# Input front layout, opening indexer-query pipeline, padded hi/lo operand tiles and tail transpose order

A Trainium2 kernel in Tile, reviewed for correctness before it was run.

## The reference

~~~python
import jax, jax.numpy as jnp
from jax import lax
import numpy as np
D_MODEL = 1024
BATCH = 1
SEQ = 256
DEPTH = 1
N_META = 16
N_HEADS = 8
HEAD_DIM = 128
ATTN_WIDTH = N_HEADS * HEAD_DIM
N_IDX_HEADS = 8
IDX_DIM = 64
TOPK_MAX = 256
CONV_WIDTH = D_MODEL
CONV_K = 3
D_FF = ((8 * D_MODEL // 3 + 255) // 256) * 256
Q_BLOCK = 128
EPS = 1e-6
IDX_SCALE = (N_IDX_HEADS ** -0.5) * (IDX_DIM ** -0.5)
_PROJ_SIZES = [ATTN_WIDTH, ATTN_WIDTH, ATTN_WIDTH,
               N_IDX_HEADS * IDX_DIM, IDX_DIM, N_IDX_HEADS,
               CONV_WIDTH, CONV_WIDTH, CONV_WIDTH,
               D_MODEL, D_MODEL]
PROJ_WIDTH = int(sum(_PROJ_SIZES))
PROJ_SPLITS = [int(s) for s in np.cumsum(_PROJ_SIZES)[:-1]]
kernel_name = "hybrid_dsa_shortconv_gated_block"
def rmsnorm(x, g):
    xf = x.astype(jnp.float32)
    y = xf * lax.rsqrt(jnp.mean(xf * xf, axis=-1, keepdims=True) + EPS)
    return (y * g.astype(jnp.float32)).astype(x.dtype)
def dsa_attention(q, k, v, q_idx, k_idx, w_idx):
    b, l = q.shape[0], q.shape[1]
    topk = min(TOPK_MAX, l // 4)
    n_blk = -(-l // Q_BLOCK)
    lp = n_blk * Q_BLOCK
    def pad(a):
        return jnp.pad(a, [(0, 0), (0, lp - l)] + [(0, 0)] * (a.ndim - 2))
    q, k, v, q_idx, k_idx, w_idx = (pad(a) for a in (q, k, v, q_idx, k_idx, w_idx))
    key_pos = jnp.arange(lp)
    def to_blocks(a):
        return jnp.moveaxis(a.reshape((b, n_blk, Q_BLOCK) + a.shape[2:]), 1, 0)
    def one_block(args):
        q_b, qi_b, w_b, start = args
        q_pos = start + jnp.arange(Q_BLOCK)
        visible = key_pos[None, :] <= q_pos[:, None]
        rel = jax.nn.relu(jnp.einsum('bthd,bsd->bths', qi_b, k_idx).astype(jnp.float32))
        score = jnp.einsum('bths,bth->bts', rel, w_b.astype(jnp.float32) * IDX_SCALE)
        score = jnp.where(visible[None], score, -jnp.inf)
        _, sel = lax.top_k(score, topk)
        k_sel = jax.vmap(lambda kb, ib: kb[ib])(k, sel)
        v_sel = jax.vmap(lambda vb, ib: vb[ib])(v, sel)
        valid = sel <= q_pos[None, :, None]
        logits = jnp.einsum('bthd,btkhd->bthk', q_b, k_sel).astype(jnp.float32) * (HEAD_DIM ** -0.5)
        logits = jnp.where(valid[:, :, None, :], logits, -jnp.inf)
        p = jax.nn.softmax(logits, axis=-1).astype(v_sel.dtype)
        return jnp.einsum('bthk,btkhd->bthd', p, v_sel)
    starts = jnp.arange(n_blk) * Q_BLOCK
    out = lax.map(one_block, (to_blocks(q), to_blocks(q_idx), to_blocks(w_idx), starts))
    out = jnp.moveaxis(out, 0, 1).reshape(b, lp, N_HEADS, HEAD_DIM)
    return out[:, :l]
def short_conv(u, w):
    return lax.conv_general_dilated(
        u, w[:, None, :].astype(u.dtype), window_strides=(1,), padding=[(CONV_K - 1, 0)],
        dimension_numbers=('NWC', 'WIO', 'NWC'), feature_group_count=u.shape[-1])
def setup_inputs(seed: int = 0) -> dict:
    key = jax.random.key(seed)
    ks = jax.random.split(key, 16)
    f32 = jnp.float32
    nrm = lambda k, shape, scale: (jax.random.normal(k, shape, f32) * scale)
    gain = lambda k: 1.0 + 0.02 * jax.random.normal(k, (DEPTH, D_MODEL), f32)
    return {
        "x": nrm(ks[0], (BATCH, SEQ, D_MODEL), 1.0),
        "meta_tokens": nrm(ks[1], (N_META, D_MODEL), 1.0),
        "norm_mix_g": gain(ks[2]),
        "w_in": nrm(ks[3], (DEPTH, D_MODEL, PROJ_WIDTH), D_MODEL ** -0.5),
        "w_attn_out": nrm(ks[4], (DEPTH, ATTN_WIDTH, D_MODEL), ATTN_WIDTH ** -0.5),
        "conv_w": nrm(ks[5], (DEPTH, CONV_K, CONV_WIDTH), CONV_K ** -0.5),
        "w_conv_out": nrm(ks[6], (DEPTH, CONV_WIDTH, D_MODEL), CONV_WIDTH ** -0.5),
        "w_out": nrm(ks[7], (DEPTH, D_MODEL, D_MODEL), D_MODEL ** -0.5),
        "norm_ffn_g": gain(ks[8]),
        "w_gate": nrm(ks[9], (DEPTH, D_MODEL, D_FF), D_MODEL ** -0.5),
        "w_up": nrm(ks[10], (DEPTH, D_MODEL, D_FF), D_MODEL ** -0.5),
        "w_down": nrm(ks[11], (DEPTH, D_FF, D_MODEL), D_FF ** -0.5),
        "norm_final_g": 1.0 + 0.02 * jax.random.normal(ks[12], (D_MODEL,), f32),
    }
def reference(x, meta_tokens, norm_mix_g, w_in, w_attn_out, conv_w, w_conv_out, w_out,
              norm_ffn_g, w_gate, w_up, w_down, norm_final_g):
    b = x.shape[0]
    meta = jnp.broadcast_to(meta_tokens[None].astype(x.dtype), (b, N_META, x.shape[-1]))
    h = jnp.concatenate([meta, x], axis=1)
    l = h.shape[1]
    for i in range(DEPTH):
        a = rmsnorm(h, norm_mix_g[i])
        proj = a @ w_in[i]
        q, k, v, qi, ki, wi, cu, cb, cc, ga, gb = jnp.split(proj, PROJ_SPLITS, axis=-1)
        y_attn = dsa_attention(q.reshape(b, l, N_HEADS, HEAD_DIM),
                               k.reshape(b, l, N_HEADS, HEAD_DIM),
                               v.reshape(b, l, N_HEADS, HEAD_DIM),
                               qi.reshape(b, l, N_IDX_HEADS, IDX_DIM), ki, wi)
        y_attn = y_attn.reshape(b, l, ATTN_WIDTH) @ w_attn_out[i]
        y_conv = (cb * short_conv(cc * cu, conv_w[i])) @ w_conv_out[i]
        mixed = jax.nn.sigmoid(ga) * y_attn + jax.nn.sigmoid(gb) * y_conv
        h = h + mixed @ w_out[i]
        f = rmsnorm(h, norm_ffn_g[i])
        h = h + (jax.nn.silu(f @ w_gate[i]) * (f @ w_up[i])) @ w_down[i]
    out = rmsnorm(h, norm_final_g)
    return out[:, N_META:]
_drawn_inputs = setup_inputs
def setup_inputs(seed=0):
    import zlib
    import numpy as np
    out = dict(_drawn_inputs(seed))
    spreads = {}
    factors = {'norm_ffn_g': 4.514, 'norm_final_g': 2.888}
    for name, (base, spread) in spreads.items():
        noise = np.random.default_rng([zlib.crc32(name.encode()), seed]).standard_normal(out[name].shape)
        drawn = base * np.exp(spread * noise) if base else spread * noise
        out[name] = __import__('jax').numpy.asarray(drawn.astype(out[name].dtype))
    for name, factor in factors.items():
        out[name] = (out[name] * factor).astype(out[name].dtype)
    return out
~~~

## The kernel before

This version passed the check below.

~~~python
from contextlib import ExitStack
import numpy as np
import concourse.bacc as bacc
import concourse.bass as bass
import concourse.tile as tile
from concourse import mybir
from concourse.bass_utils import run_bass_kernel_spmd
from concourse.masks import make_identity
F32 = mybir.dt.float32
R = mybir.dt.float32r
AF = mybir.ActivationFunctionType
OP = mybir.AluOpType
P = 128
D = 1024
KT = D // P
S = 256
META = 16
L = S + META
H = 8
HD = 128
NI = 8
DI = 64
TOPK = min(256, L // 4)
FF = 2816
NF = FF // P
EPS = 1e-6
IDX_SCALE = (NI ** -0.5) * (DI ** -0.5)
SCALE = HD ** -0.5
NEG = -3e38
BIAS = -1e30
SEEN = (P + META, L)
OFF = (0, P + META)
RAW = 7
HIS = 7
LOS = 6
AHEAD = 4
WARM = 4
QI = 4
WQ = QI * P
WIDE = WQ + L + 8
FIRST = [(1, 2), (2, 3), (3, 4), (4, 6), (6, 8)]
def unit_order():
    units = [("qi", j) for j in range(QI)] + [("ki", 0)]
    for j in range(KT):
        units += [("cc", j), ("cu", j), ("cb", j)]
    for h in range(H):
        units += [("k", h), ("q", h), ("v", h)]
    units += [("ga", 0), ("gb", 0), ("co", 0), ("ga", 1), ("gb", 1), ("co", 1), ("ao", 0), ("ao", 1)]
    for j in range(2, KT):
        units += [("ga", j), ("gb", j), ("co", j), ("ao", j)]
    units += [("wo", j) for j in range(KT)]
    for j in range(NF):
        units += [("gate", j), ("up", j)]
    units += [("down", j) for j in range(NF)]
    return units
UNITS = unit_order()
def program(nc, tc, front, by_token, weights, out):
    ctx = ExitStack()
    pool = lambda name, bufs: ctx.enter_context(tc.tile_pool(name=name, bufs=bufs))
    one = pool("one", 1)
    two = pool("two", 2)
    three = pool("three", 3)
    ring = pool("ring", 12)
    raws = pool("raws", RAW - QI)
    his = pool("his", HIS)
    los = pool("los", LOS)
    acc = ctx.enter_context(tc.tile_pool(name="acc", bufs=4, space=bass.MemoryType.PSUM))
    misc = ctx.enter_context(tc.tile_pool(name="misc", bufs=4, space=bass.MemoryType.PSUM))
    ctx.enter_context(tc.manual_schedule())
    act = nc.scalar.activation
    mm = nc.tensor.matmul
    V = nc.vector
    G = nc.gpsimd
    def bank():
        return acc.tile([P, 512], F32, name="acc")
    def side():
        return misc.tile([P, 512], F32, name="misc")
    def temp(n=L):
        t = ring.tile([P, L], F32, name="temp")
        return t[:, 0:n]
    class Pair:
        def __init__(self, where, shape, name):
            self.hi = where.tile(shape, R, name=name + "_hi")
            self.lo = where.tile(shape, R, name=name + "_lo")
    class Twin:
        def __init__(self, where, n, name):
            self.both = where.tile([P, KT, 2, n], R, name=name)
            self.hi, self.lo = self.both[:, :, 0], self.both[:, :, 1]
        def pair(self, k, c0):
            return self.both[:, k, :, c0:c0 + S]
        def high(self, k, c0):
            return self.hi[:, k, c0:c0 + S]
    class Apart:
        def __init__(self, where, name):
            self.both = where.tile([P, 2, KT, S], R, name=name)
            self.hi, self.lo = self.both[:, 0], self.both[:, 1]
        def pair(self, k, c0):
            return self.both[:, :, k]
        def high(self, k, c0):
            return self.hi[:, k]
    class Quarters:
        def __init__(self, where, name):
            self.both = where.tile([P, KT, 4, P + META // 2], R, name=name)
            self.hi, self.lo = self.both[:, :, 0:2, 0:P], self.both[:, :, 2:4, 0:P]
        def pair(self, k, c0):
            return self.both[:, k, :, 0:P]
        def high(self, k, c0):
            return self.hi[:, k]
    in_two = lambda w: w.rearrange("p (e c) -> p e c", e=2)
    raw = {}
    high = {}
    got = {}
    state = {"dma": 0, "hi": 0, "lo": 0}
    pending = []
    def flush():
        while pending:
            pending.pop(0)()
    def split(hi, lo, src, now=False):
        act(hi, src, AF.Copy)
        low = lambda: V.tensor_sub(lo, src, hi.bitcast(F32))
        if now:
            low()
        else:
            pending.append(low)
    def load_to(n):
        while state["dma"] < min(n, len(UNITS)):
            i = state["dma"]
            slot = i % RAW
            if slot < QI:
                raw[i] = strips[:, 2 * slot:2 * slot + 2]
            else:
                raw[i] = raws.tile([P, 2, WQ], F32, name="raw")
            nc.sync.dma_start(raw[i], weights[i - QI].rearrange("p (e c) -> p e c", e=2))
            state["dma"] += 1
    def high_to(n):
        while state["hi"] < min(n, len(UNITS)):
            i = state["hi"]
            high[i] = his.tile([P, D], R, name="whi")
            act(in_two(high[i]), raw[i], AF.Copy)
            state["hi"] += 1
    def split_to(n):
        high_to(n)
        while state["lo"] < min(n, len(UNITS)):
            i = state["lo"]
            lo = los.tile([P, D], R, name="wlo")
            V.tensor_sub(in_two(lo), raw.pop(i), in_two(high[i].bitcast(F32)))
            got[i] = (high.pop(i), lo)
            state["lo"] += 1
            load_to(i + 1 + RAW)
    def ahead(i):
        n = min(AHEAD, i - QI)
        split_to(i + 1 + n)
        high_to(i + 2 + n)
        flush()
    ones = one.tile([P, 1], F32, name="ones")
    V.memset(ones, 1.0)
    act(temp(1), ones, AF.Copy)
    stacks = [(one.tile([64 + META, P], R, name=f"vm{b}"), one.tile([64 + META, S], R, name=f"pm{b}")) for b in range(2)]
    half = one.tile([P, 3], F32, name="half")
    V.memset(half, -0.5)
    first_in = one.tile([P, KT, WIDE], F32, name="front")
    half_q = WQ // 2
    for c in (slice(half_q, WIDE), slice(0, half_q)):
        nc.sync.dma_start(first_in[:, 0, c], front[:, 0, c])
    for a, b in FIRST:
        nc.sync.dma_start(first_in[:, a:b], front[:, a:b])
    strips = first_in[:, :, 0:WQ]
    h_all = first_in[:, :, WQ:WQ + L]
    hT = h_all[:, :, META:L]
    g_mix, g_ffn, g_fin, cw = ([first_in[:, k, WQ + L + i:WQ + L + i + n] for k in range(KT)]
                               for i, n in ((0, 1), (1, 1), (2, 1), (3, 3)))
    zeros = temp(S)
    G.memset(zeros, 0.0)
    for pair in stacks:
        for t in pair:
            act(t, zeros[0:64 + META, 0:t.shape[1]], AF.Copy)
    state["dma"] = QI
    load_to(QI + 2)
    x_all = one.tile([P, 3, D], F32, name="big0")
    nc.sync.dma_start(x_all[0:META, 2], by_token[0:META])
    for t in range(2):
        nc.sync.dma_start(x_all[:, t], by_token[META + t * P:META + t * P + P])
    load_to(RAW)
    mean = one.tile([P, 3], F32, name="mean")
    steep = one.tile([P, 2, 2], F32, name="steep")
    V.memset(mean, 1.0)
    ident = one.tile([P, P], F32, name="ident")
    make_identity(nc, ident)
    def warm(n):
        o = bank()
        for _ in range(n):
            mm(o[:, 0:S], nc.const_aps.tensor(1.0, [P, P], F32), nc.const_aps.tensor(1.0, [P, S], F32), start=True, stop=True)
    ALL = [(0, META), (META, P), (META + P, P)]
    B = [(0, P), (P, P)]
    def token_sums(parts, groups, where=bank):
        o = [where() for _ in groups]
        for t, (c0, n) in enumerate(groups):
            for i, sq in enumerate(parts):
                mm(o[t][0:n, 0:1], sq[:, c0:c0 + n], ones, start=i == 0, stop=i == len(parts) - 1)
        return o
    def inverse_rms(o, r):
        V.tensor_scalar(r, o[:, 0:1], 1.0 / D, EPS, op0=OP.mult, op1=OP.add)
        G.tensor_tensor(r, r, half[:, 0:1], OP.pow)
    def spread(r, groups, where=side):
        o = where()
        for i, (c0, n) in enumerate(groups):
            nc.tensor.transpose(o[:, c0:c0 + n], r[0:n, i:i + 1].to_broadcast([n, P]), ident[0:n, 0:n])
        return o
    uT = Twin(one, L, "aT")
    rstd = one.tile([P, L], F32, name="rstd")
    rstd2 = one.tile([P, L], F32, name="rstd2")
    def three_passes(o, wh, wl, xh, xl, first, last):
        mm(o, wh, xh, start=first, stop=False)
        mm(o, wh, xl, start=False, stop=False)
        mm(o, wl, xh, start=False, stop=last)
    def narrow(i, src, c0=0, midway=None):
        n = src.hi.shape[2]
        o = bank()[:, 0:n - c0]
        hi, lo = got.pop(i)
        w = lambda k: slice(k * P, k * P + P)
        for k in range(KT):
            if midway and k == KT // 2:
                midway()
            xh, xl = src.hi[:, k, c0:n], src.lo[:, k, c0:n]
            three_passes(o, hi[:, w(k)], lo[:, w(k)], xh, xl, k == 0, k == KT - 1)
        return o
    def halves(o):
        return o.rearrange("p (h c) -> p h c", h=2)
    def accumulate(h, o):
        V.tensor_tensor(h, h, o[:, 0:S], OP.add)
        if o.shape[1] > S:
            V.tensor_tensor(h, h, o[:, S:2 * S], OP.add)
    def total(o):
        t = temp(S)
        act(t, o[:, S:2 * S], AF.Copy)
        V.tensor_tensor(t, o[:, 0:S], t, OP.add)
        return t
    def into(o, x):
        return o.rearrange("p (h c) -> p h c", h=x.shape[1]) if len(x.shape) == 3 else o
    def wide_high(o, w, src, k, c0, **kw):
        x = src.pair(k, c0)
        mm(into(o, x), w, x, **kw)
    def wide_low(o, w, src, k, c0, **kw):
        x = src.high(k, c0)
        mm(into(o[:, 0:S], x), w, x, **kw)
    def product(i, src, c0=0, midway=None):
        o = bank()
        hi, lo = got.pop(i)
        w = lambda k: slice(k * P, k * P + P)
        for k in range(KT - 1):
            if midway and k == KT // 2:
                midway()
            wide_high(o, hi[:, w(k)], src, k, c0, start=k == 0, stop=False)
            wide_low(o, lo[:, w(k)], src, k, c0, start=False, stop=False)
        k = KT - 1
        wide_low(o, lo[:, w(k)], src, k, c0, start=False, stop=False)
        wide_high(o, hi[:, w(k)], src, k, c0, start=False, stop=True)
        return o
    bias = one.tile([P, OFF[1] + L], F32, name="bias")
    qi = one.tile([P, NI, S], R, name="big2")
    scratch = one.tile([P, 2, OFF[1] + L], F32, name="scratch")
    sc, work = scratch[:, 0], scratch[:, 1]
    wsc = one.tile([P, 2, NI], F32, name="wsc")
    ki = Pair(one, [P, L], "ki")
    def indexer_keys(o):
        k = temp(L)[0:DI]
        V.tensor_tensor(k, o[0:DI], rstd[0:DI], OP.mult)
        act(ki.hi[0:DI], k, AF.Copy)
        act(ki.hi[DI:P], k, AF.Copy)
        V.tensor_sub(ki.lo[0:DI], k, ki.hi[0:DI].bitcast(F32))
        act(ki.lo[DI:P], ki.lo[0:DI].bitcast(F32), AF.Copy)
        wT = temp(S)
        rows = slice(DI, DI + NI)
        V.scalar_tensor_tensor(wT[rows], o[rows, META:L], IDX_SCALE, rstd2[rows, META:L], op0=OP.mult, op1=OP.mult)
        return wT[rows]
    def indexer_weights(wT):
        rows = slice(DI, DI + NI)
        o = side()
        for t in range(2):
            nc.tensor.transpose(o[:, t * NI:t * NI + NI], wT[:, t * P:t * P + P], ident[rows, rows])
        V.tensor_copy(wsc.rearrange("p t n -> p (t n)"), o[:, 0:2 * NI])
    def indexer_queries(o, j):
        rows = [(slice(e * DI, e * DI + DI), slice(DI - e * DI, P - e * DI)) for e in range(2)]
        for e, (mine, other) in enumerate(rows):
            act(qi[mine, 2 * j + e], o[mine, 0:S], AF.Copy)
        for e, (mine, other) in enumerate(rows):
            V.tensor_sub(qi[other, 2 * j + e], o[mine, 0:S], qi[mine, 2 * j + e].bitcast(F32))
    def scores(t, head):
        n = SEEN[t]
        o = side()
        c = slice(t * P, t * P + P)
        mm(o[:, 0:n], qi[:, head, c], ki.hi[:, 0:n], start=True, stop=False)
        mm(o[:, 0:n], qi[:, head, c], ki.lo[:, 0:n], start=False, stop=True)
        r = temp(n)
        act(r, o[:, 0:n], AF.Relu)
        s = sc[:, OFF[t]:OFF[t] + n]
        w = wsc[:, t, head:head + 1]
        if head == 0:
            V.tensor_scalar(s, r, w, None, op0=OP.mult)
        else:
            V.scalar_tensor_tensor(s, r, w, s, op0=OP.mult, op1=OP.add)
    def causal(t):
        s = sc[:, OFF[t] + SEEN[t] - P:OFF[t] + SEEN[t]]
        G.affine_select(s, s, [[-1, P]], OP.is_ge, NEG, base=0, channel_multiplier=1)
    def topk_steps(t):
        cols = slice(OFF[t], OFF[t] + SEEN[t])
        s, w, b = sc[:, cols], work[:, cols], bias[:, cols]
        rounds = -(-TOPK // 8)
        cur = s
        for i in range(rounds):
            m8 = ring.tile([P, 8], F32, name="m8")
            V.max(m8, cur)
            left = TOPK - i * 8
            if left < 8:
                V.memset(m8[:, left:8], NEG)
            V.match_replace(w, m8, cur, NEG)
            cur = w
            yield
        V.tensor_tensor(b, w, s, OP.is_equal)
        act(b, b, AF.Copy, scale=BIAS)
        yield
    keep = {}
    def later(tag):
        if tag not in keep:
            keep[tag] = Apart(one, tag)
        return keep[tag]
    yT = lambda: later("big0")
    attn = lambda: later("big1")
    mix = lambda: later("big2")
    steps = []
    tasks = [(t, head) for t in range(2) for head in range(NI)]
    def conv_gate(o):
        t = temp(S + 2)
        act(t, o, AF.Copy)
        G.tensor_tensor(t, t, rstd2[:, META - 2:L], OP.mult)
        keep["cc"] = t
    def conv_in(j, cu):
        u = temp(S + 2)
        V.tensor_tensor(u, cu, keep.pop("cc"), OP.mult)
        taps = [temp(S) for _ in range(3)]
        for i, t in enumerate(taps):
            act(t, u[:, i:S + i], AF.Copy, scale=cw[j][:, i:i + 1])
        c = taps[0]
        G.tensor_tensor(c, c, taps[1], OP.add)
        G.tensor_tensor(c, c, taps[2], OP.add)
        G.tensor_tensor(c, c, rstd[:, META:L], OP.mult)
        keep["conv"] = c
    def conv_out(j, cb):
        c = keep.pop("conv")
        def gated():
            V.tensor_tensor(c, c, cb, OP.mult)
            split(yT().hi[:, j], yT().lo[:, j], c)
        keep["gated"] = gated
    def logits():
        k, q = keep["k"], keep["q"]
        o = side()
        for t in range(2):
            c = slice(t * P, t * P + P)
            three_passes(o[:, OFF[t]:OFF[t] + SEEN[t]], q.hi[:, c], q.lo[:, c], k.hi[:, 0:SEEN[t]], k.lo[:, 0:SEEN[t]],
                         True, True)
        p = three.tile([P, OFF[1] + L], F32, name="p")
        mx = ring.tile([P, 2], F32, name="mx")
        sm = ring.tile([P, 2], F32, name="sm")
        for t in range(2):
            cols = slice(OFF[t], OFF[t] + SEEN[t])
            V.tensor_tensor_reduce(p[:, cols], o[:, cols], bias[:, cols], 1.0, NEG, OP.add, OP.max, mx[:, t:t + 1])
        V.tensor_tensor(mx, mx, steep[:, 0], OP.mult)
        for t in range(2):
            cols = slice(OFF[t], OFF[t] + SEEN[t])
            act(p[:, cols], p[:, cols], AF.Exp, bias=mx[:, t:t + 1], scale=steep[:, 1, t:t + 1], accum_out=sm[:, t:t + 1])
        keep["p"], keep["sm"] = p, sm
    def normalise():
        p, sm = keep["p"], keep["sm"]
        V.reciprocal(sm, sm)
        for t in range(2):
            cols = slice(OFF[t], OFF[t] + SEEN[t])
            V.tensor_scalar(p[:, cols], p[:, cols], sm[:, t:t + 1], None, op0=OP.mult)
    def values(h):
        vT = keep.pop("vT")
        o = side()
        nc.tensor.transpose(o[:, 0:P], vT[:, META:META + P], ident)
        nc.tensor.transpose(o[:, P:2 * P], vT[:, META + P:L], ident)
        nc.tensor.transpose(o[0:META, 2 * P:3 * P], vT[:, 0:META], ident)
        v = Pair(two, [P, 2 * P], "v")
        vm = stacks[h % 2][0]
        om = o[0:META, 2 * P:3 * P]
        scaled = [(v.hi[:, t * P:t * P + P], v.lo[:, t * P:t * P + P], o[:, t * P:t * P + P], mean[:, t + 1:t + 2])
                  for t in range(2)]
        meta = mean[0:META, 0:1]
        scaled.append((vm[0:META], vm[64:64 + META], om, meta))
        for hi, _, src, r in scaled:
            act(hi, src, AF.Copy, scale=r)
        act(vm[32:32 + META], om, AF.Copy, scale=meta)
        def low():
            for hi, lo, src, r in scaled:
                V.scalar_tensor_tensor(lo, src, r, hi.bitcast(F32), op0=OP.mult, op1=OP.subtract)
        pending.append(low)
        keep["v"] = v
    def turned(h):
        p = keep.pop("p")
        o = side()
        for i, c in enumerate((META, OFF[1] + META, OFF[1] + META + P)):
            nc.tensor.transpose(o[:, i * P:i * P + P], p[:, c:c + P], ident)
        om = side()
        for t in range(2):
            nc.tensor.transpose(om[0:META, t * P:t * P + P], p[:, OFF[t]:OFF[t] + META], ident)
        pt = two.tile([P, 2, 3 * P], R, name="pt")
        pm = stacks[h % 2][1]
        split(pt[:, 0], pt[:, 1], o[:, 0:3 * P])
        om = om[0:META, 0:S]
        act(pm[0:META], om, AF.Copy)
        act(pm[64:64 + META], om, AF.Copy)
        pending.append(lambda: V.tensor_sub(pm[32:32 + META], om, pm[0:META].bitcast(F32)))
        keep["pt"] = pt
    def attend(h):
        v, pt = keep.pop("v"), keep.pop("pt")
        vm, pm = stacks[h % 2]
        o = side()
        mm(halves(o), v.hi[:, 0:P], pt[:, :, 0:S], start=True, stop=False)
        mm(o[:, 0:S], v.lo[:, 0:P], pt[:, 0, 0:S], start=False, stop=False)
        mm(o[:, 0:S], vm, pm, start=False, stop=False)
        mm(o[:, P:S], v.lo[:, P:S], pt[:, 0, S:S + P], start=False, stop=False)
        mm(halves(o)[:, :, P:S], v.hi[:, P:S], pt[:, :, S:S + P], start=False, stop=True)
        split(attn().hi[:, h], attn().lo[:, h], total(o))
    def step(i):
        kind, j = UNITS[i]
        final = i == first["wo"] - 1
        if (kind, j) in (("gb", 1), ("ao", 0)):
            flush()
        if not final:
            ahead(i)
        if kind == "cc":
            o = narrow(i, uT, META - 2)
            some_scores()
            conv_gate(o)
        elif kind == "cu":
            o = narrow(i, uT, META - 2)
            if j == 0:
                indexer_weights(keep.pop("wi"))
            some_scores()
            if j:
                keep.pop("gated")()
            else:
                indexer_queries(queries[3], 3)
            conv_in(j, o)
        elif kind == "cb":
            o = narrow(i, uT, META)
            some_scores()
            conv_out(j, o)
        elif kind == "k":
            o = narrow(i, uT)
            behind(j, 0)
            t = temp()
            V.tensor_tensor(t, o, rstd, OP.mult)
            k = Pair(two, [P, L], "k")
            split(k.hi, k.lo, t)
            if j == 0:
                keep.pop("gated")()
            keep["k"] = k
        elif kind == "q":
            if j:
                normalise()
            o = total(product(i, uT, META)) if j else narrow(i, uT, META)
            q = Pair(two, [P, S], "q")
            split(q.hi, q.lo, o, now=j == 0)
            keep["q"] = q
        elif kind == "v":
            o = narrow(i, uT)
            behind(j, 2)
            vT = temp(L)
            act(vT, o, AF.Copy)
            keep["vT"] = vT
        elif kind in ("ga", "gb"):
            if (kind, j) == ("gb", 0):
                normalise()
            o = product(i, uT, META) if j > 1 else narrow(i, uT, META)
            if (kind, j) == ("ga", 0):
                behind(H, 0)
            if (kind, j) == ("ga", 1):
                behind(H, 2)
            t = total(o) if j > 1 else temp(S)
            V.tensor_tensor(t, t if j > 1 else o, rstd[:, META:L], OP.mult)
            act(t, t, AF.Sigmoid)
            keep[kind, j] = t
        elif kind == "co":
            o = product(i, yT(), midway=(lambda: attend(H - 1)) if j == 1 else None)
            t = keep["gb", j]
            V.tensor_tensor(t, t, total(o), OP.mult)
        elif kind == "ao":
            o = total(product(i, attn())) if j < KT - 1 else narrow(i, attn())
            t = keep.pop(("ga", j))
            V.tensor_tensor(t, t, o, OP.mult)
            V.tensor_tensor(t, t, keep.pop(("gb", j)), OP.add)
            split(mix().hi[:, j], mix().lo[:, j], t, now=final)
        if final:
            ahead(i)
        if steps:
            next(steps.pop(0))
    def behind(j, stage):
        if stage == 0 and j > 1:
            attend(j - 2)
        if stage == 0 and 0 < j <= H:
            logits()
        if stage == 2 and j > 0:
            values(j - 1)
            turned(j - 1)
    def some_scores():
        for _ in range(2):
            if tasks:
                t, head = tasks.pop(0)
                scores(t, head)
                if head == NI - 1:
                    causal(t)
                    steps.extend([topk_steps(t)] * (-(-TOPK // 8) + 1))
    first = {}
    for i, (kind, j) in enumerate(UNITS):
        first.setdefault(kind, i)
    warm(WARM)
    queries = [side() for _ in range(QI)]
    for k in range(KT):
        i, c = k // 2, slice((k % 2) * 512, (k % 2) * 512 + 512)
        if k % 2 == 0:
            high[i], low = his.tile([P, D], R, name="whi"), los.tile([P, D], R, name="wlo")
        if k:
            act(uT.hi[:, k], h_all[:, k], AF.Copy, scale=g_mix[k])
            act(high[i][:, c], strips[:, k], AF.Copy)
        else:
            V.tensor_scalar(uT.hi[:, k], h_all[:, k], g_mix[k], None, op0=OP.mult)
            for part in (slice(half_q, WQ), slice(0, half_q)):
                act(high[i][:, part], strips[:, k, part], AF.Copy)
        V.scalar_tensor_tensor(uT.lo[:, k], h_all[:, k], g_mix[k], uT.hi[:, k].bitcast(F32),
                               op0=OP.mult, op1=OP.subtract)
        V.tensor_sub(low[:, c], strips[:, k], high[i][:, c].bitcast(F32))
        w = [slice(c.start + j * P, c.start + j * P + P) for j in range(QI)]
        for j in range(QI) if k else (2, 3, 0, 1):
            mm(queries[j][:, 0:S], high[i][:, w[j]], uT.hi[:, k, META:L], start=k == 0, stop=False)
        for j in range(QI):
            mm(queries[j][:, 0:S], high[i][:, w[j]], uT.lo[:, k, META:L], start=False, stop=False)
        for j in range(QI):
            mm(queries[j][:, 0:S], low[:, w[j]], uT.hi[:, k, META:L], start=False, stop=k == KT - 1)
        if k % 2:
            high.pop(i)
            state["hi"] = state["lo"] = i + 1
            load_to(i + 1 + RAW)
    def mean_square(col, n, t):
        act(x_all[0:n, t], x_all[0:n, t], AF.Square, scale=D ** -0.5, accum_out=mean[0:n, col:col + 1])
    def all_rms():
        o = spread(mean, ALL, bank)
        act(rstd, o[:, 0:L], AF.Copy)
        act(rstd2, o[:, 0:L], AF.Square)
    split_to(QI + 2)
    mean_square(0, META, 2)
    mean_square(1, P, 0)
    x = x_all[:, 1]
    V.tensor_tensor_reduce(x, x, x, 1.0 / D, 0.0, OP.mult, OP.add, mean[:, 2:3])
    V.tensor_scalar(mean, mean, EPS, None, op0=OP.add)
    G.tensor_tensor(mean, mean, half, OP.pow)
    indexer_queries(queries[0], 0)
    indexer_queries(queries[1], 1)
    split_to(QI + 3)
    indexer_queries(queries[2], 2)
    keys = narrow(QI, uT)
    high_to(QI + 4)
    gate = narrow(QI + 1, uT, META - 2, midway=all_rms)
    for sign in range(2):
        V.tensor_scalar(steep[:, sign], mean[:, 1:3], (2 * sign - 1) * SCALE, None, op0=OP.mult)
    keep["wi"] = indexer_keys(keys)
    conv_gate(gate)
    for i in range(QI + 2, first["wo"]):
        step(i)
    by_half = lambda h: h.rearrange("p (t c) -> p t c", t=2)
    fT = Quarters(one, "aT")
    sq_sum = one.tile([P, S], F32, name="sq_sum")
    def squares(j, h):
        if j == 0:
            act(sq_sum, h, AF.Square)
        else:
            sq = temp(S)
            act(sq, h, AF.Square)
            if j == KT - 1:
                return sq
            G.tensor_tensor(sq_sum, sq_sum, sq, OP.add)
    for j in range(KT):
        i = first["wo"] + j
        ahead(i)
        o = product(i, mix()) if j < KT - 1 else narrow(i, mix())
        h = hT[:, j]
        accumulate(h, o)
        act(fT.hi[:, j], by_half(h), AF.Copy, scale=g_ffn[j])
        pending.append(lambda j=j, h=h: V.scalar_tensor_tensor(
            fT.lo[:, j], by_half(h), g_ffn[j], fT.hi[:, j].bitcast(F32), op0=OP.mult, op1=OP.subtract))
        if j == KT - 1:
            flush()
        sq_last = squares(j, h)
    gu = [Apart(one, f"big{b}") for b in range(3)]
    rstd = rstd[:, 0:S]
    for j in range(NF):
        i = first["gate"] + 2 * j
        ahead(i)
        og = product(i, fT)
        if j == 0:
            o = token_sums([sq_sum, sq_last], B)
            r = ring.tile([P, 2], F32, name="rt")
            for t in range(2):
                V.tensor_scalar(r[:, t:t + 1], o[t][:, 0:1], 1.0 / D, EPS, op0=OP.mult, op1=OP.add)
            G.tensor_tensor(r, r, half[:, 0:2], OP.pow)
            ahead(i + 1)
            ou = product(i + 1, fT)
            act(rstd, spread(r, B)[:, 0:S], AF.Copy)
        s = total(og)
        V.tensor_tensor(s, s, rstd, OP.mult)
        act(s, s, AF.Silu)
        G.tensor_tensor(s, s, rstd, OP.mult)
        if j:
            ahead(i + 1)
            ou = product(i + 1, fT)
        V.tensor_tensor(s, s, total(ou), OP.mult)
        split(gu[j // KT].hi[:, j % KT], gu[j // KT].lo[:, j % KT], s)
    for j in range(KT):
        o = bank()
        for k in range(NF):
            b = j * NF + k
            i = first["down"] + b // KT
            if b % KT == 0:
                ahead(i)
            hi, lo = got[i]
            w = slice((b % KT) * P, (b % KT) * P + P)
            x = gu[k // KT]
            if j == KT - 1:
                three_passes(o[:, 0:S], hi[:, w], lo[:, w], x.hi[:, k % KT], x.lo[:, k % KT], k == 0, k == NF - 1)
            elif k < NF - 1:
                wide_high(o, hi[:, w], x, k % KT, 0, start=k == 0, stop=False)
                wide_low(o, lo[:, w], x, k % KT, 0, start=False, stop=False)
            else:
                wide_low(o, lo[:, w], x, k % KT, 0, start=False, stop=False)
                wide_high(o, hi[:, w], x, k % KT, 0, start=False, stop=True)
            if b % KT == KT - 1:
                got.pop(i)
        h = hT[:, j]
        if j < KT - 1:
            accumulate(h, o)
            squares(j, h)
        else:
            sq_last = temp(S)
            for c0, n in B:
                c = slice(c0, c0 + n)
                V.tensor_tensor(h[:, c], h[:, c], o[:, c], OP.add)
                act(sq_last[:, c], h[:, c], AF.Square)
        act(h, h, AF.Copy, scale=g_fin[j])
    tps = [[side() for _ in range(2)] for _ in range(2)]
    def turn_out(t, k):
        n = k // 2
        c = (n // 2) * S + (k % 2) * P
        nc.tensor.transpose(tps[t][n % 2][:, c:c + P], hT[:, k, t * P:t * P + P], ident)
    for t in range(2):
        for k in range(3):
            turn_out(t, k)
    o = token_sums([sq_sum, sq_last], B)
    for t in range(2):
        for k in range(3, KT):
            turn_out(t, k)
    r = ring.tile([P, 2], F32, name="rt")
    for t in range(2):
        inverse_rms(o[t], r[:, t:t + 1])
    y_out = one.tile([P, 2, D], F32, name="big0")
    y = [y_out[:, t] for t in range(2)]
    for t in range(2):
        for n in range(2):
            of = slice(n * S, n * S + S)
            act(y[t][:, 2 * n * S:2 * n * S + S], tps[t][0][:, of], AF.Copy, scale=r[:, t:t + 1])
            V.tensor_scalar(y[t][:, 2 * n * S + S:2 * n * S + 2 * S], tps[t][1][:, of], r[:, t:t + 1], None, op0=OP.mult)
            nc.sync.dma_start(out[t * P:t * P + P, n * 512:n * 512 + 512], y[t][:, n * 512:n * 512 + 512])
    ctx.close()
def by_columns(w):
    n = w.shape[1]
    return w.reshape(-1, P, n // P, P).transpose(2, 0, 1, 3).reshape(-1, KT, P, P).transpose(0, 2, 1, 3).reshape(-1, P, D)
def columns(v):
    return v.reshape(-1, KT, P).transpose(2, 0, 1).reshape(P, -1)
def kernel(x, meta_tokens, norm_mix_g, w_in, w_attn_out, conv_w, w_conv_out, w_out,
           norm_ffn_g, w_gate, w_up, w_down, norm_final_g):
    f = lambda a: np.asarray(a)
    w_in = f(w_in)[0]
    sizes = [("q", 1024), ("k", 1024), ("v", 1024), ("qi", 512), ("ki", 64), ("wi", 8),
             ("cu", 1024), ("cb", 1024), ("cc", 1024), ("ga", 1024), ("gb", 1024)]
    parts, c = {}, 0
    for name, n in sizes:
        parts[name] = w_in[:, c:c + n]
        c += n
    blocks = {n: by_columns(parts[n]) for n in ("q", "k", "v", "cu", "cb", "cc", "ga", "gb")}
    blocks["ki"] = by_columns(np.concatenate([parts["ki"], parts["wi"], parts["ki"][:, 0:P - DI - NI]], axis=1))
    blocks["ao"] = by_columns(f(w_attn_out)[0])
    blocks["co"] = by_columns(f(w_conv_out)[0])
    blocks["wo"] = by_columns(f(w_out)[0])
    blocks["gate"] = by_columns(f(w_gate)[0])
    blocks["up"] = by_columns(f(w_up)[0])
    blocks["down"] = by_columns(f(w_down)[0])
    h = np.concatenate([f(meta_tokens), f(x)[0]])
    taps = f(conv_w)[0].reshape(3, KT, P).transpose(2, 1, 0).reshape(P, KT, 3)
    gains = [columns(g)[:, :, None] for g in (f(norm_mix_g)[0], f(norm_ffn_g)[0], f(norm_final_g))]
    arrays = {
        "front": np.concatenate([parts["qi"].reshape(KT, P, WQ).transpose(1, 0, 2), h.reshape(L, KT, P).transpose(2, 1, 0),
                                 *gains, taps, np.zeros((P, KT, 2), np.float32)], axis=2),
        "by_token": h,
        "weights": np.stack([blocks[kind][j] for kind, j in UNITS[QI:]]),
    }
    nc = bacc.Bacc("TRN2", target_bir_lowering=False, num_devices=1)
    feeds, args = {}, {}
    for name, a in arrays.items():
        a = np.ascontiguousarray(a)
        feeds[f"in_{name}_dram"] = a
        args[name] = nc.dram_tensor(f"in_{name}_dram", a.shape, mybir.dt.from_np(a.dtype), kind="ExternalInput").ap()
    out = nc.dram_tensor("out_0_dram", (S, D), F32, kind="ExternalOutput").ap()
    with tile.TileContext(nc) as tc:
        program(nc, tc, out=out, **args)
    r = run_bass_kernel_spmd(nc, [feeds], core_ids=[0])
    return r.results[0]["out_0_dram"].reshape(1, S, D)
~~~

## The change

The change reorders the `front` array so that activations, gains and taps precede the query weights, and loads it as flat contiguous pieces so the first DMA brings enough to begin work. The first two trips of the opening loop are staggered: half of strip 0 is split and multiplied early, and the low half of its second part is deferred behind the next strip's activation split. The hi/lo pairs of the later operands move to a per-k padded layout, and `sq_sum` takes over the finished `scratch` slot to pay for the space. The final transposes are regrouped so that token group 0 completes earlier.

~~~diff
--- before.py
+++ after.py
@@ -37,9 +37,11 @@
 WARM = 4
 QI = 4
 WQ = QI * P
 WIDE = WQ + L + 8
-FIRST = [(1, 2), (2, 3), (3, 4), (4, 6), (6, 8)]
+HEAD = WIDE - WQ
+CUT = WIDE - WQ // 2
+FIRST = [(0, CUT), (CUT, 2 * WIDE)] + [(a * WIDE, b * WIDE) for a, b in ((2, 3), (3, 4), (4, 6), (6, 8))]
 def unit_order():
     units = [("qi", j) for j in range(QI)] + [("ki", 0)]
     for j in range(KT):
         units += [("cc", j), ("cu", j), ("cb", j)]
@@ -89,14 +91,14 @@
         def pair(self, k, c0):
             return self.both[:, k, :, c0:c0 + S]
         def high(self, k, c0):
             return self.hi[:, k, c0:c0 + S]
-    class Apart:
+    class Padded:
         def __init__(self, where, name):
-            self.both = where.tile([P, 2, KT, S], R, name=name)
-            self.hi, self.lo = self.both[:, 0], self.both[:, 1]
+            self.both = where.tile([P, KT, 2, L], R, name=name)
+            self.hi, self.lo = self.both[:, :, 0, 0:S], self.both[:, :, 1, 0:S]
         def pair(self, k, c0):
-            return self.both[:, :, k]
+            return self.both[:, k, :, 0:S]
         def high(self, k, c0):
             return self.hi[:, k]
     class Quarters:
         def __init__(self, where, name):
@@ -158,17 +160,15 @@
     stacks = [(one.tile([64 + META, P], R, name=f"vm{b}"), one.tile([64 + META, S], R, name=f"pm{b}")) for b in range(2)]
     half = one.tile([P, 3], F32, name="half")
     V.memset(half, -0.5)
     first_in = one.tile([P, KT, WIDE], F32, name="front")
-    half_q = WQ // 2
-    for c in (slice(half_q, WIDE), slice(0, half_q)):
-        nc.sync.dma_start(first_in[:, 0, c], front[:, 0, c])
+    flat = first_in.rearrange("p k c -> p (k c)")
     for a, b in FIRST:
-        nc.sync.dma_start(first_in[:, a:b], front[:, a:b])
-    strips = first_in[:, :, 0:WQ]
-    h_all = first_in[:, :, WQ:WQ + L]
+        nc.sync.dma_start(flat[:, a:b], front[:, a:b])
+    strips = first_in[:, :, HEAD:WIDE]
+    h_all = first_in[:, :, 0:L]
     hT = h_all[:, :, META:L]
-    g_mix, g_ffn, g_fin, cw = ([first_in[:, k, WQ + L + i:WQ + L + i + n] for k in range(KT)]
+    g_mix, g_ffn, g_fin, cw = ([first_in[:, k, L + i:L + i + n] for k in range(KT)]
                                for i, n in ((0, 1), (1, 1), (2, 1), (3, 3)))
     zeros = temp(S)
     G.memset(zeros, 0.0)
     for pair in stacks:
@@ -321,9 +321,9 @@
         yield
     keep = {}
     def later(tag):
         if tag not in keep:
-            keep[tag] = Apart(one, tag)
+            keep[tag] = Padded(one, tag)
         return keep[tag]
     yT = lambda: later("big0")
     attn = lambda: later("big1")
     mix = lambda: later("big2")
@@ -516,29 +516,47 @@
     for i, (kind, j) in enumerate(UNITS):
         first.setdefault(kind, i)
     warm(WARM)
     queries = [side() for _ in range(QI)]
+    part = WQ // 2
+    cuts = [slice(0, part), slice(part, WQ)]
+    pairs = [range(0, QI // 2), range(QI // 2, QI)]
     for k in range(KT):
-        i, c = k // 2, slice((k % 2) * 512, (k % 2) * 512 + 512)
+        i, c0 = k // 2, (k % 2) * WQ
         if k % 2 == 0:
             high[i], low = his.tile([P, D], R, name="whi"), los.tile([P, D], R, name="wlo")
-        if k:
+        hi, lo = high[i][:, c0:c0 + WQ], low[:, c0:c0 + WQ]
+        w = [slice(j * P, j * P + P) for j in range(QI)]
+        u_high = lambda: V.tensor_scalar(uT.hi[:, k], h_all[:, k], g_mix[k], None, op0=OP.mult)
+        u_low = lambda: V.scalar_tensor_tensor(uT.lo[:, k], h_all[:, k], g_mix[k], uT.hi[:, k].bitcast(F32),
+                                               op0=OP.mult, op1=OP.subtract)
+        w_high = lambda c: act(hi[:, c], strips[:, k, c], AF.Copy)
+        w_low = lambda c: V.tensor_sub(lo[:, c], strips[:, k, c], hi[:, c].bitcast(F32))
+        if k == 0:
+            u_high()
+            w_high(cuts[0])
+            u_low()
+            w_low(cuts[0])
+            w_high(cuts[1])
+            late = [lambda: w_low(cuts[1])]
+        elif k == 1:
+            u_high()
+            late[0]()
+            w_high(slice(0, WQ))
+            u_low()
+            w_low(slice(0, WQ))
+        else:
             act(uT.hi[:, k], h_all[:, k], AF.Copy, scale=g_mix[k])
-            act(high[i][:, c], strips[:, k], AF.Copy)
-        else:
-            V.tensor_scalar(uT.hi[:, k], h_all[:, k], g_mix[k], None, op0=OP.mult)
-            for part in (slice(half_q, WQ), slice(0, half_q)):
-                act(high[i][:, part], strips[:, k, part], AF.Copy)
-        V.scalar_tensor_tensor(uT.lo[:, k], h_all[:, k], g_mix[k], uT.hi[:, k].bitcast(F32),
-                               op0=OP.mult, op1=OP.subtract)
-        V.tensor_sub(low[:, c], strips[:, k], high[i][:, c].bitcast(F32))
-        w = [slice(c.start + j * P, c.start + j * P + P) for j in range(QI)]
-        for j in range(QI) if k else (2, 3, 0, 1):
-            mm(queries[j][:, 0:S], high[i][:, w[j]], uT.hi[:, k, META:L], start=k == 0, stop=False)
-        for j in range(QI):
-            mm(queries[j][:, 0:S], high[i][:, w[j]], uT.lo[:, k, META:L], start=False, stop=False)
-        for j in range(QI):
-            mm(queries[j][:, 0:S], low[:, w[j]], uT.hi[:, k, META:L], start=False, stop=k == KT - 1)
+            w_high(slice(0, WQ))
+            u_low()
+            w_low(slice(0, WQ))
+        for group in pairs if k == 0 else [range(QI)]:
+            for j in group:
+                mm(queries[j][:, 0:S], hi[:, w[j]], uT.hi[:, k, META:L], start=k == 0, stop=False)
+            for j in group:
+                mm(queries[j][:, 0:S], hi[:, w[j]], uT.lo[:, k, META:L], start=False, stop=False)
+            for j in group:
+                mm(queries[j][:, 0:S], lo[:, w[j]], uT.hi[:, k, META:L], start=False, stop=k == KT - 1)
         if k % 2:
             high.pop(i)
             state["hi"] = state["lo"] = i + 1
             load_to(i + 1 + RAW)
@@ -569,9 +587,9 @@
     for i in range(QI + 2, first["wo"]):
         step(i)
     by_half = lambda h: h.rearrange("p (t c) -> p t c", t=2)
     fT = Quarters(one, "aT")
-    sq_sum = one.tile([P, S], F32, name="sq_sum")
+    sq_sum = one.tile([P, S], F32, name="scratch")
     def squares(j, h):
         if j == 0:
             act(sq_sum, h, AF.Square)
         else:
@@ -591,9 +609,9 @@
             fT.lo[:, j], by_half(h), g_ffn[j], fT.hi[:, j].bitcast(F32), op0=OP.mult, op1=OP.subtract))
         if j == KT - 1:
             flush()
         sq_last = squares(j, h)
-    gu = [Apart(one, f"big{b}") for b in range(3)]
+    gu = [Padded(one, f"big{b}") for b in range(3)]
     rstd = rstd[:, 0:S]
     for j in range(NF):
         i = first["gate"] + 2 * j
         ahead(i)
@@ -651,15 +669,13 @@
     def turn_out(t, k):
         n = k // 2
         c = (n // 2) * S + (k % 2) * P
         nc.tensor.transpose(tps[t][n % 2][:, c:c + P], hT[:, k, t * P:t * P + P], ident)
-    for t in range(2):
-        for k in range(3):
-            turn_out(t, k)
+    for k in range(6):
+        turn_out(0, k)
     o = token_sums([sq_sum, sq_last], B)
-    for t in range(2):
-        for k in range(3, KT):
-            turn_out(t, k)
+    for t, k in [(0, 6), (0, 7)] + [(1, k) for k in range(KT)]:
+        turn_out(t, k)
     r = ring.tile([P, 2], F32, name="rt")
     for t in range(2):
         inverse_rms(o[t], r[:, t:t + 1])
     y_out = one.tile([P, 2, D], F32, name="big0")
@@ -697,10 +713,10 @@
     h = np.concatenate([f(meta_tokens), f(x)[0]])
     taps = f(conv_w)[0].reshape(3, KT, P).transpose(2, 1, 0).reshape(P, KT, 3)
     gains = [columns(g)[:, :, None] for g in (f(norm_mix_g)[0], f(norm_ffn_g)[0], f(norm_final_g))]
     arrays = {
-        "front": np.concatenate([parts["qi"].reshape(KT, P, WQ).transpose(1, 0, 2), h.reshape(L, KT, P).transpose(2, 1, 0),
-                                 *gains, taps, np.zeros((P, KT, 2), np.float32)], axis=2),
+        "front": np.concatenate([h.reshape(L, KT, P).transpose(2, 1, 0), *gains, taps, np.zeros((P, KT, 2), np.float32),
+                                 parts["qi"].reshape(KT, P, WQ).transpose(1, 0, 2)], axis=2).reshape(P, KT * WIDE),
         "by_token": h,
         "weights": np.stack([blocks[kind][j] for kind, j in UNITS[QI:]]),
     }
     nc = bacc.Bacc("TRN2", target_bir_lowering=False, num_devices=1)
~~~

## The check

The check is the build for the chip, then a run in the instruction-level simulator with its race detector on. The run must end, and the outputs must be finite and agree with the reference within bounds. The ways it can end:

A. it passes
B. a data race: two accesses to the same memory (SBUF, PSUM or DRAM) that nothing orders, a PSUM bank conflict among them
C. a semaphore race: a wait that different increments can meet, or an increment or clear that is not ordered with a wait and can change what the wait sees
D. deadlock or hang: instructions wait on each other for ever, whether the build finds the cycle, the simulator stops, or the run times out
E. NaN or inf turns up in an output or on the way
F. wrong values: finite, but they differ from the reference by more than the check allows
G. a read of memory that was never written or still holds another tile's data, or an access out of bounds
H. the build refuses the kernel: no space, an operand or instruction that the hardware rules do not allow, or a check of the builder such as low-precision accumulation
I. the chip stops the program with an error

## The review, before the run

**Opening loop (least trusted).** `low` comes from `los.tile([P, D], R, name="wlo")`, and at k=0 `lo` is its columns 0:512. On that trip the only write to it is `w_low(cuts[0])`, columns 0:256. The second half is deferred: `late = [lambda: w_low(cuts[1])]`.

The same trip then emits all its matmuls, `for group in pairs if k == 0 else [range(QI)]`. The second group is j=2,3, so `mm(queries[j][:, 0:S], lo[:, w[j]], ...)` reads columns 256:384 and 384:512. Nothing has written them by that point in the code. Tile derives dependencies from program order, so no later write can become the producer of this read. This is the first use of the first `wlo` slot, so the bytes are also untouched physically.

The deferred call does not repair this. `w_low`, `lo`, `hi` and `k` are variables of `program`, and Python looks them up when the lambda runs. At k=1 all of them are rebound before `late[0]()`. The call therefore computes k=1's low part:

- It reads `strips[:, 1, 256:512]` and `high[0][:, 768:1024]`.
- `w_high(slice(0, WQ))` for k=1 comes on the following line, so that `hi` range is unwritten too.
- Strip 0's low columns 256:512 are never produced anywhere.

There are thus two reads of never-written SBUF, one on TensorE and one on VectorE. Both reads take bytes that nothing wrote, so `queries[2]` and `queries[3]` are poisoned; the simulator fills such memory with NaN. The report could name either the read or the NaN.

The other k=0 operands are safe. `u_high`, `u_low`, `w_high(cuts[0])` and `w_high(cuts[1])` run in the trip that defines them. For k≥2, high precedes low and both precede the matmuls.

**Front layout: safe.** WIDE=792, HEAD=280, CUT=536. The host row is 272+3+3+2+512=792, matching `h_all` 0:272, gains and taps at 272:278 and `strips` 280:792. The pieces 0:536, 536:1584, then k=2, 3, 4–5 and 6–7 cover all 6336 columns once. `flat` is a view of the same tile, so DMA writes and later reads are tracked together.

**Strip reuse: safe.** `load_to` overwrites strips 0 and 1 only after the k=1 code, and the earlier ACT and VectorE readers order it.

**Padded tiles: safe.** `hi` is [P,8,256], so `src.hi.shape[2]` in `narrow` is still 256. `pair` gives [P,2,256] with step 272, which `into` matches. Columns 256:272 are never read.

**SBUF space: tight but fits.** Three `big` slots grow from 16384 to 17408 bytes (+3072), and moving `sq_sum` returns 1024. The sum is about 211,900 bytes per partition against about 212,992 usable, which leaves roughly 1 KiB for constants.

**`sq_sum` in `scratch`: safe.** TOPK=68 gives 9 rounds, so 10 steps per token block and 20 in all. They start at `cu` 1 and end at `cb` 7, long before `wo`. The first write of `sq_sum` waits for that release.

**PSUM: safe.** Each of the four `queries` has its own bank, started once at k=0 and stopped at k=7. Four `misc` and four `acc` banks make eight.

**Tail: safe.** Each (t,k) transpose is still issued exactly once, to the same column, before the reads. Only the order changes.

**Semaphores and deadlock.** All waits are generated by Tile from backward dependencies, and no new slot cycle appears.

**Numerics.** Were the missing low part finite garbage, the indexer selection would be wrong. The read of never-written SBUF makes it fail sooner.

Chances: A 2%, B 1%, C 1%, D 1%, E 35%, F 4%, G 52%, H 3%, I 1%.

Forecast: G.

## The result

The version read memory that it had not written, or went out of bounds.

~~~text
RuntimeError: Attempt to read data for sbuf tensor whi_143 (id: 31) accessed memory that's uninitialized
~~~

## The repair

A later version passed the same check. Against the failing version:

~~~diff
--- before.py
+++ after.py
@@ -526,26 +526,22 @@
             high[i], low = his.tile([P, D], R, name="whi"), los.tile([P, D], R, name="wlo")
         hi, lo = high[i][:, c0:c0 + WQ], low[:, c0:c0 + WQ]
         w = [slice(j * P, j * P + P) for j in range(QI)]
-        u_high = lambda: V.tensor_scalar(uT.hi[:, k], h_all[:, k], g_mix[k], None, op0=OP.mult)
+        u_high = lambda k: V.tensor_scalar(uT.hi[:, k], h_all[:, k], g_mix[k], None, op0=OP.mult)
         u_low = lambda: V.scalar_tensor_tensor(uT.lo[:, k], h_all[:, k], g_mix[k], uT.hi[:, k].bitcast(F32),
                                                op0=OP.mult, op1=OP.subtract)
         w_high = lambda c: act(hi[:, c], strips[:, k, c], AF.Copy)
         w_low = lambda c: V.tensor_sub(lo[:, c], strips[:, k, c], hi[:, c].bitcast(F32))
         if k == 0:
-            u_high()
+            u_high(0)
             w_high(cuts[0])
             u_low()
             w_low(cuts[0])
             w_high(cuts[1])
-            late = [lambda: w_low(cuts[1])]
-        elif k == 1:
-            u_high()
-            late[0]()
-            w_high(slice(0, WQ))
-            u_low()
-            w_low(slice(0, WQ))
+            u_high(1)
+            w_low(cuts[1])
         else:
-            act(uT.hi[:, k], h_all[:, k], AF.Copy, scale=g_mix[k])
+            if k > 1:
+                act(uT.hi[:, k], h_all[:, k], AF.Copy, scale=g_mix[k])
             w_high(slice(0, WQ))
             u_low()
             w_low(slice(0, WQ))
~~~

## Why

The opening loop defers one instruction with `late = [lambda: w_low(cuts[1])]` at k=0 and runs it at k=1 with `late[0]()`. The lambda holds no values. `w_low` is `lambda c: V.tensor_sub(lo[:, c], strips[:, k, c], hi[:, c].bitcast(F32))`, and Python looks up `w_low`, `lo`, `hi` and `k` when it is called.

By then the k=1 trip has rebound them. At k=1, `i` is 0 and `c0` is 512, so `hi` is columns 512:1024 of the same `whi` tile. With `cuts[1]` = 256:512, the call reads columns 768:1024 of it. Their writer, `w_high(slice(0, WQ))`, is the next line, so Tile has no earlier writer for VectorE to wait on. The simulator stops there with "whi_143 ... uninitialized".

Elimination ties the message to this read. The k=0 matmuls read `whi` columns 0:512, which both `w_high` cuts have written. From k=1 on, the other readers follow a full `w_high`. Later `whi` tiles are written whole in `high_to` before use.

A second fault comes from the same deferral. Strip 0's low part for columns 256:512 is never produced, yet the k=0 matmuls for j=2,3 read `lo[:, w[j]]` there. That tile is `wlo`, which the message does not name. The two reads are on different engines and touch different tiles, and the code shows no data dependence that orders them. Why VectorE's was reported first is not settled.

The reported read would by itself leave no trace in the result. It writes `low` columns 768:1024, and `w_low(slice(0, WQ))` overwrites all of 512:1024 before the k=1 matmuls. The `wlo` read is the one that enters `queries[2]` and `queries[3]`.

In the repair, these lines remove the fault:

- The deferred list and its call are gone, and `w_low(cuts[1])` runs inside the k=0 branch. There `k`, `hi` and `lo` still mean strip 0, and both `w_high` cuts have been emitted.
- The call now stands before the k=0 matmuls, so the `wlo` columns have a writer that Tile can order before TensorE. Both reads are cured, not silenced.

The other lines serve the schedule. `u_high = lambda k:` with `u_high(1)` lets the next strip's activation split still go ahead of `w_low(cuts[1])` on VectorE. `u_high(0)` follows from the new signature. The `if k > 1:` guard avoids issuing that split again on ScalarE, and dropping `elif k == 1` sends k=1 through the common path.

Binding `lo`, `hi` and `k` as default arguments of `w_low`, and `w_low` itself in the deferred lambda, while keeping the deferral would remove the reported `whi` read. It would still leave the `wlo` write after its matmuls in code order (not run).

The later version keeps the flat front, the padded tiles, the moved `sq_sum` and the tail order, and it passes. None of these caused the failure.

## On a chip

By the code, yes: the k=0 matmuls for `queries[2]` and `queries[3]` would add products with whatever bytes lay in `wlo` columns 256:512, and strip 0's true low part there would be missing. The read that the message names would do no lasting harm, since its output is overwritten before use. No chip run is shown.

## The review in hindsight

The review forecast G and named both consequences of the deferral. The deciding step was asking what the lambda's names mean when it is called: "all of them are rebound before `late[0]()`". It then gave the unwritten range, `high[0][:, 768:1024]`, in the tile that the simulator named, and noted that the writer "comes on the following line".

One step is loose. It says of the two reads together, "so `queries[2]` and `queries[3]` are poisoned". Only the `wlo` read reaches them. The VectorE result lands in `low` columns 768:1024, and `w_low(slice(0, WQ))` rewrites that range before any matmul reads it. Following the deferred instruction's output three lines further, to `w_low(slice(0, WQ))`, would have separated the reported read from the harmful one.

It left open whether the report would name the read or the NaN, and did not say which of the two reads would come first; no data dependence in the code orders them. Its closing of the layout, space and tail questions agrees with the later version passing with those parts unchanged.

## What to carry to other kernels

When a kernel generator defers an instruction in a Python lambda across a loop trip, write out what each captured name holds at the call, and bind loop variables, slices and any helper lambda that the loop redefines as arguments. Then check separately that the deferred write is emitted before its first reader, because Tile takes dependencies from code order and a later write cannot feed an earlier read. When a tool names one unwritten tile, follow every consequence of the same line, since the read that corrupts the result may be another one.
